# Transformer layer with convolution, sparse attention and routed experts

A Trainium2 kernel in raw Bass, and a series of changes to it. Each change is traced through the code, then its result is given.

The kernel runs one layer over T = 512 tokens in TB = 4 blocks of 128 rows: normalisation, projections, a convolution branch and a masked attention branch that are gated and merged, then a layer of routed experts. Each engine runs its own instruction stream: SP and Act start plain loads and stores, PE does matmuls and transposes, Act empties PSUM and applies table functions, DVE does elementwise work and routing, and Pool does powers, bias sums and the indirect DMAs. Large buffers such as `gates` and `conv_buf` are reused from phase to phase. In the expert loop Pool gathers the rows of tile t + 1 into `xg` while tile t is computed, and scatters `ys` to `y_dram`. Outside PE's in-order matmuls, order between instructions whose bytes overlap, on one engine or two, comes from counted semaphores.

## The inputs

The reference program's inputs, by name, type and shape:

~~~text
x: float32 [1, 512, 1024]
g_mix: float32 [1, 1024]
w_in: float32 [1, 1024, 4136]
conv_w: float32 [1, 31, 512]
conv_b: float32 [1, 512]
conv_ln_g: float32 [1, 512]
conv_ln_b: float32 [1, 512]
w_conv_out: float32 [1, 512, 1024]
w_attn_out: float32 [1, 512, 1024]
w_out: float32 [1, 1024, 1024]
rel_bias: float32 [32, 8]
g_ffn: float32 [1, 1024]
w_group_router: float32 [1, 1024, 4]
b_group_router: float32 [1, 4]
w_expert_router: float32 [1, 4, 1024, 8]
b_expert_router: float32 [1, 4, 8]
w_e_gate: float32 [1, 32, 1024, 256]
w_e_up: float32 [1, 32, 1024, 256]
w_e_down: float32 [1, 32, 256, 1024]
g_final: float32 [1024]
~~~

## The kernel

This version passes the check below. Parts that the changes do not touch are left out, as marked.

~~~python
from contextlib import ExitStack
import numpy as np
import concourse.bass as bass
from concourse import mybir
F32 = mybir.dt.float32
BF16 = mybir.dt.bfloat16
I32 = mybir.dt.int32
U32 = mybir.dt.uint32
ALU = mybir.AluOpType
ACT = mybir.ActivationFunctionType
AX = mybir.AxisListType.X
P = 128
BANK = 512
NEG = -3.0e38
MASKED = -1.0e30
EPS = 1e-6
CHUNK = 64
HEAD_DIM = 64
TOPK = 128
BIG_ROW = 4096
BUCKET_STARTS = [0, 1, 2, 3, 4, 5, 6, 7, 8, 12, 16, 23, 32, 46, 64, 91]
def bucket_runs(lowest, highest):
    ends = [s - 1 for s in BUCKET_STARTS[1:]] + [1 << 20]
    runs = []
    for k in range(15, -1, -1):
        runs.append((-ends[k], -max(BUCKET_STARTS[k], 1), 16 + k))
    for k in range(16):
        runs.append((BUCKET_STARTS[k], ends[k], k))
    clipped = [(max(a, lowest), min(b, highest), k) for a, b, k in runs]
    return [(a, b, k) for a, b, k in clipped if a <= b]
def spread(ap, axis, n):
    shape = list(ap.shape)
    shape.insert(axis, n)
    return ap.unsqueeze(axis).to_broadcast(shape)
def build(nc, x, g_mix, w_in, conv_w, conv_b, conv_ln_g, conv_ln_b, w_conv_out, w_attn_out, w_out,
          rel_bias, g_ffn, w_gr, b_gr, w_er, b_er, w_e_gate, w_e_up, w_e_down, g_final, out):
    _, T, D = x.shape
    TB = T // P
    KD = D // P
    C = conv_w.shape[2]
    CC = C // P
    TAPS = conv_w.shape[1]
    PAD = TAPS - 1
    H = rel_bias.shape[1]
    NG, EG = w_er.shape[1], w_er.shape[3]
    NE = NG * EG
    FF = w_e_gate.shape[3]
    SLOTS = 64
    PAIRS = NE // 2
    MAXT = 32
    assert PAIRS + (2 * T - PAIRS) // SLOTS < MAXT
    IH, ID = 8, 32
    LW = NG + NE
    GROUP = 4
# ... lines 55 to 57 left out
    NSMALL = ID + IH
    h2_dram = nc.dram_tensor("h2_rows", (T, D), F32).ap()
    y_dram = nc.dram_tensor("expert_rows", (2 * T, D), F32).ap()
    bias_dram = nc.dram_tensor("bias_by_distance", (H, P, 640), F32).ap()
    with ExitStack() as ctx:
        def sb(name, shape, dt=F32):
            return ctx.enter_context(nc.sbuf_tensor(name, shape, dt))
        def sem(name):
            return ctx.enter_context(nc.semaphore(name))
        bank = [ctx.enter_context(nc.psum_tensor(f"bank{i}", [P, BANK], F32)) for i in range(8)]
        REG = 2 * 3 * 2048
# ... lines 69 to 87 left out
        w_dn = [r[:, 8192:12288].rearrange("p (e j n) -> p e j n", e=2, j=2) for r in region]
        xr = sb("x_rows", [P, TB, D])
        gates = sb("gates", [P, 2 * KD, T])
        gA, gB = gates[:, 0:KD, :], gates[:, KD:2 * KD, :]
        h2row = gates[:, KD:2 * KD, :].rearrange("p k n -> p (k n)").rearrange("p (b n) -> p b n", b=TB)
        gflat = gates[:, :, :].rearrange("p k n -> p (k n)")
        xg = gflat[:, 0:1024]
        xTs = gflat[:, 1024:2048].rearrange("p (k n) -> p k n", k=KD)
        hid = gflat[:, 2048:2304]
        sil = gflat[:, 2304:2560]
        hidT = gflat[:, 2560:2816].rearrange("p (j n) -> p j n", j=2)
        ys = gflat[:, 2816:3840]
        yrow = gflat[:, 4096:8192].rearrange("p (u n) -> p u n", u=4)
        conv_buf = sb("conv_buf", [P, 2 * CC, T])
        yv, sT = conv_buf[:, 0:CC, :], conv_buf[:, CC:2 * CC, :]
        h2T = conv_buf
        qT = sb("qT", [P, CC, T])
        g_bc = qT[:, :, :].rearrange("p k n -> p (k n)").rearrange("p (u n) -> p u n", u=2)
# ... lines 106 to 115 left out
        MOFF = [0, 128, 384, 768]
# ... lines 117 to 124 left out
        rev = sb("rev", [P, EG])
        mhalf = sb("mhalf", [P, 1])
        cvrow = r1[0:TAPS + 3, 4096:4096 + C]
        cv = sb("cv", [P, CC, TAPS + 3])
# ... lines 129 to 132 left out
        wi = sb("wi", [P, TB, IH])
        ss = sb("ss", [P, 3, TB])
        rs = sb("rs", [P, 3, TB])
        m8 = sb("m8", [P, 8])
# ... lines 137 to 146 left out
        def piece(words):
            cut[0] += words
            return gluf[:, cut[0] - words:cut[0]]
# ... lines 150 to 160 left out
        cnt = sb("cnt", [P, NE])
        cnti = sb("cnti", [P, NE], I32)
        nseg = sb("nseg", [P, PAIRS])
        tend = sb("tend", [P, PAIRS])
        hib = sb("hib", [P, NE])
        tab = sb("tab", [P, PAIRS + 1], I32)
        posc = sb("posc", [P, 2 * TB])
        hic = sb("hic", [P, 2 * TB])
        posi = sb("posi", [P, 2 * TB], I32)
        loi = sb("loi", [P, 2 * TB], I32)
        segi = sb("segi", [P, 2 * TB], I32)
        hi = sb("hi", [P, 2 * TB])
        ohhi = piece(2 * TB * 64).rearrange("p (c n) -> p c n", c=2 * TB)
        ohlo = mask[:, 0:256].bitcast(BF16).rearrange("p (c n) -> p c n", c=2 * TB)
        ohv = mask[:, 256:768].bitcast(BF16).rearrange("p (c u n) -> p c u n", c=2 * TB, u=2)
        inv = sb("inv", [P, MAXT])
        dst = sb("dst", [P, MAXT])
        dsti = sb("dsti", [P, MAXT], I32)
        toki = sb("toki", [P, MAXT], I32)
        sidx = sb("sidx", [P, MAXT], U32)
        gidx = sb("gidx", [P, MAXT], U32)
        carrier = sb("carrier", [P, 2])
        gi1 = sb("gi1", [P, 1], U32)
        si1 = sb("si1", [P, 1], U32)
        wts = sb("wts", [P, 2, TB])
        ld_x = [sem(f"ld_x{b}") for b in range(TB)]
        ld_rows = sem("ld_rows")
        ld_gmix = sem("ld_gmix")
        ld_relb = sem("ld_relb")
        ld_win = [sem("ld_win0"), sem("ld_win1")]
        ld_small = sem("ld_small")
        ld_wco = sem("ld_wco")
        ld_wao = sem("ld_wao")
        ld_wout = sem("ld_wout")
        ld_router = sem("ld_router")
        ld_gbc = sem("ld_gbc")
        st_bias = sem("st_bias")
        ld_bias = sem("ld_bias")
        st_h2 = sem("st_h2")
        ld_gu = [sem("ld_gu0"), sem("ld_gu1")]
        ld_dn = [sem("ld_dn0"), sem("ld_dn1")]
        gather_done = sem("gather_done")
        scatter_done = sem("scatter_done")
        ld_y = [sem("ld_y0"), sem("ld_y1")]
        st_out = sem("st_out")
        names = """consts_ready ss_done var_ready rstd_ready h_ready cv_mm xt_mm xt_ev g_ready proj_mm proj_ev
            glu_done conv_step vt_mm vt_ev ix_mm ix_relu ix_acc mask_ready conv_ready ln_mm yc_ready sq_ready
            lnvar_ready lnrstd_ready z_ready silu_ready co_mm co_ev bm_ready qk_mm lg_done nm_ready ex_done
            p_ready pt_mm pt_ev pv_mm ot_ev ao_mm ao_ev merged wo_mm wo_ev h2_ready x2_mm x2_ev wr_ready
            rt_mm rt_ev exp_in exp_out m_ready rank_mm oh_ready tab_mm tab_ready gu_mm silu_g hid_ready
            hidT_mm hidT_ev y_mm yev_a yev_v xg_mm xtev_a xtev_v idx_copy y_add o_ready dve_chain pool_chain
            init_mem sumsq3""".split()
        S = {n: sem(n) for n in names}
# ... lines 214 to 219 left out
        def _(sp):
            for b in range(TB):
                sp.dma_start(xr[:, b, :], x[0, b * P:(b + 1) * P, :]).then_inc(ld_x[b], 16)
            for g in range(8):
                if g >= 2:
# ... lines 225 to 242 left out
            def load_pair(slot, pair):
                for e in range(2):
                    ex = pair * 2 + e
                    for m, w in enumerate((w_e_gate, w_e_up)):
                        sp.dma_start(w_gu[slot][:, e, m, :, :],
                                     w[0, bass.ds(ex, 1)].rearrange("a (p k) f -> p (a k) f", k=KD))\
                            .then_inc(ld_gu[slot], 16)
            def load_down(slot, pair):
                for e in range(2):
                    ex = pair * 2 + e
                    sp.dma_start(w_dn[slot][:, e, :, :],
                                 w_e_down[0, bass.ds(ex, 1)].rearrange("a (p j) n -> p (a j) n", j=2))\
                        .then_inc(ld_dn[slot], 16)
# ... lines 256 to 261 left out
            for b in range(TB):
                sp.wait_ge(S["h2_ready"], b + 1)
                sp.dma_start(h2_dram[b * P:(b + 1) * P, :], h2row[:, b, :]).then_inc(st_h2, 16)
            sp.wait_ge(S["tab_ready"], 1)
            with sp.Fori(1, PAIRS // 2) as i:
                for slot in range(2):
# ... lines 268 to 280 left out
            for b in range(TB):
                sp.wait_ge(S["o_ready"], b + 1)
                sp.dma_start(out[0, b * P:(b + 1) * P, :], xr[:, b, :]).then_inc(st_out, 16)
            sp.wait_ge(st_out, 16 * TB)
        @block.gpsimd
        def _(pool):
            g = nc.gpsimd
            done = [0]
            def link(ins):
                done[0] += 1
                ins.then_inc(S["pool_chain"], 1)
                pool.wait_ge(S["pool_chain"], done[0])
            g.memset(mhalf[:], -0.5)
            link(g.memset(ident[:], 0.0))
            link(g.affine_select(out=ident[:], in_=ident[:], compare_op=ALU.not_equal, fill=1.0, base=0,
# ... lines 296 to 299 left out
            g.memset(gdist[:], 0.0)
            g.memset(ones_b[:], 1.0).then_inc(S["consts_ready"], 1)
            pool.wait_ge(S["consts_ready"], 1)
            for b in range(TB):
                pool.wait_ge(S["var_ready"], b + 1)
                g.tensor_tensor(rs[:, 0, b:b + 1], ss[:, 0, b:b + 1], mhalf[:], ALU.pow)\
                    .then_inc(S["rstd_ready"], 1)
            g.affine_select(out=before[:], in_=ones_b[:], compare_op=ALU.is_gt, fill=0.0, base=0,
                            pattern=[[1, P]], channel_multiplier=-1)
            g.iota(iota64[:], pattern=[[1, 64]], base=0, channel_multiplier=0, allow_small_or_imprecise_dtypes=True)
            g.iota(part1[:], pattern=[[1, 1]], base=1, channel_multiplier=1, allow_small_or_imprecise_dtypes=True)
            g.iota(blkcode[:], pattern=[[T, 2], [P, TB]], base=0, channel_multiplier=0,
                   allow_small_or_imprecise_dtypes=True)
            g.iota(half32[:], pattern=[[0, PAIRS], [32, 2]], base=0, channel_multiplier=0,
                   allow_small_or_imprecise_dtypes=True)
            g.iota(rev[:], pattern=[[-1, EG]], base=EG, channel_multiplier=0, allow_small_or_imprecise_dtypes=True)
            link(g.memset(mask[:, 0:P], 0.0))
            g.memset(mask[0:CHUNK, CHUNK:P], MASKED).then_inc(S["consts_ready"], 1)
            pool.wait_ge(S["lnvar_ready"], 1)
            g.tensor_tensor(work[:], score[:], mhalf[:].to_broadcast([P, T]), ALU.pow).then_inc(S["lnrstd_ready"], 1)
            pool.wait_ge(ld_bias, 16)
            pool.wait_ge(S["consts_ready"], 2)
            for i, (b, gr) in enumerate(attn):
                n = P * (b + 1)
                if b and gr == 0:
                    pool.wait_ge(S["mask_ready"], b)
                for r in range(4):
                    at_ = 4 * i + r
                    if at_ >= 2:
                        pool.wait_ge(S["lg_done"], at_ - 1)
                    m0 = T - n
                    g.tensor_tensor(bm[:, at_ % 2, 0:n], bias[:, 4 * gr + r, m0:T], mask[:, MOFF[b]:MOFF[b] + n],
                                    ALU.add).then_inc(S["bm_ready"], 1)
            for b in range(TB):
                pool.wait_ge(S["var_ready"], TB + b + 1)
                g.tensor_tensor(rs[:, 1, b:b + 1], ss[:, 1, b:b + 1], mhalf[:], ALU.pow)\
                    .then_inc(S["rstd_ready"], 1)
            pool.wait_ge(S["merged"], KD)
            pool.wait_ge(S["wo_mm"], 2 * TB)
            g.memset(xg, 0.0).then_inc(S["init_mem"], 1)
            pool.wait_ge(S["init_mem"], 1)
            pool.wait_ge(st_h2, 16 * TB)
            pool.wait_ge(S["tab_ready"], 2)
            def hold(n):
                g.tensor_tensor(carrier[:, n:n + 1], mhalf[:], mhalf[:], ALU.add)
            last_token = pool.to_reg(T - 1)
            last_row = pool.to_reg(2 * T - 1)
            def gather(t):
                g.tensor_copy(gi1[:], gidx[:, bass.ds(t, 1)]).then_inc(S["idx_copy"], 1)
                pool.wait_ge(S["idx_copy"], 2 * t + 1)
                g.indirect_dma_start(out=xg, out_offset=None, in_=h2_dram,
                                     in_offset=bass.IndirectOffsetOnAxis(ap=gi1[:], axis=0),
                                     bounds_check=last_token, oob_is_err=False).then_inc(gather_done, 16)
            tiles = pool.value_load(tab[0:1, PAIRS:PAIRS + 1], min_val=PAIRS, max_val=MAXT - 1)
            gather(0)
            with pool.Fori(0, tiles) as t:
                pool.wait_ge(S["xg_mm"], 2 * t + 2)
                pool.wait_ge(gather_done, 16 * t + 16)
                pool.wait_ge(scatter_done, 16 * t)
                g.tensor_copy(si1[:], sidx[:, bass.ds(t, 1)]).then_inc(S["idx_copy"], 1)
                g.tensor_copy(gi1[:], gidx[:, bass.ds(t + 1, 1)]).then_inc(S["idx_copy"], 1)
                pool.wait_ge(S["idx_copy"], 2 * t + 3)
                hold(0)
                g.indirect_dma_start(out=xg, out_offset=None, in_=h2_dram,
                                     in_offset=bass.IndirectOffsetOnAxis(ap=gi1[:], axis=0),
                                     bounds_check=last_token, oob_is_err=False).then_inc(gather_done, 16)
                pool.wait_ge(S["yev_a"], t + 1)
                pool.wait_ge(S["yev_v"], t + 1)
                hold(1)
                g.indirect_dma_start(out=y_dram, out_offset=bass.IndirectOffsetOnAxis(ap=si1[:], axis=0),
                                     in_=ys, in_offset=None,
                                     bounds_check=last_row, oob_is_err=False).then_inc(scatter_done, 16)
            pool.wait_ge(gather_done, tiles * 16 + 16)
            for b in range(TB):
                pool.wait_ge(S["var_ready"], 2 * TB + b + 1)
                g.tensor_tensor(rs[:, 2, b:b + 1], ss[:, 2, b:b + 1], mhalf[:], ALU.pow)\
                    .then_inc(S["rstd_ready"], 1)
        @block.tensor
        def _(pe):
            mm = nc.tensor.matmul
            tr = nc.tensor.transpose
            pe.wait_ge(S["consts_ready"], 1)
            pe.wait_ge(ld_rows, 64)
            for c in range(CC):
                last = tr(bank[0][:, c * (TAPS + 3):(c + 1) * (TAPS + 3)], cvrow[:, c * P:(c + 1) * P],
                          ident[0:TAPS + 3, 0:TAPS + 3])
            last.then_inc(S["cv_mm"], 1)
            def transpose_rows(rows, ready, mm_sem, ev_sem, n0):
                for b in range(TB):
                    pe.wait_ge(ready, n0 + b + 1)
                    view = rows[:, b, :].rearrange("p (q k) -> p k q", k=KD)
                    for kh in range(2):
                        n = 2 * b + kh
                        if n >= 2:
                            pe.wait_ge(ev_sem, n - 1)
                        for kk in range(4):
                            last = tr(bank[6 + n % 2][:, kk * P:(kk + 1) * P], view[:, 4 * kh + kk, :], ident[:])
                        last.then_inc(mm_sem, 1)
            transpose_rows(hrow, S["h_ready"], S["xt_mm"], S["xt_ev"], 0)
            pe.wait_ge(S["xt_ev"], 2 * TB)
            def project(j, parity, w):
                pe.wait_ge(S["proj_ev"], j)
                m = w.shape[2]
                for k in range(KD):
                    last = mm(bank[parity][0:m, :], w[:, k, :], hT[:, k, :], start=(k == 0), stop=(k == KD - 1))
                last.then_inc(S["proj_mm"], 1)
# ... lines 406 to 453 left out
            def logits(i):
                b, gr = attn[i]
                n = P * (b + 1)
                for r in range(4):
                    h = 4 * gr + r
                    lo = HEAD_DIM * (h % 2)
                    if i:
                        pe.wait_ge(S["lg_done"], 4 * (i - 1) + r + 1)
                    mm(bank[2 + r][:, 0:n], qT[lo:lo + HEAD_DIM, h // 2, b * P:(b + 1) * P],
                       kT[lo:lo + HEAD_DIM, gr, 0:n], start=True, stop=True).then_inc(S["qk_mm"], 1)
# ... lines 464 to 530 left out
            def transpose_tile(t):
                pe.wait_ge(gather_done, 16 * t + 16)
                view = xg.rearrange("p (q k) -> p k q", k=KD)
                for kh in range(2):
                    for kk in range(4):
                        last = tr(bank[6 + kh][:, kk * P:(kk + 1) * P], view[:, 4 * kh + kk, :], ident[:])
                    last.then_inc(S["xg_mm"], 1)
# ... lines 538 to 568 left out
                                              w_dn[slot][:, e, j, n * BANK:(n + 1) * BANK],
                                              start=(j == 0), stop=(j == 1))
                            last.then_inc(S["y_mm"], 1)
        @block.scalar
        def _(act):
            a = nc.scalar.activation
            act.dma_start(cvrow[0:TAPS, :], conv_w[0]).then_inc(ld_rows, 16)
            act.dma_start(cvrow[TAPS:TAPS + 1, :], conv_b).then_inc(ld_rows, 16)
            act.dma_start(cvrow[TAPS + 1:TAPS + 2, :], conv_ln_g).then_inc(ld_rows, 16)
            act.dma_start(cvrow[TAPS + 2:TAPS + 3, :], conv_ln_b).then_inc(ld_rows, 16)
            act.dma_start(gmix[:], g_mix[0].rearrange("(p k) -> p k", k=KD)).then_inc(ld_gmix, 16)
            with nc.allow_non_contiguous_dma(reason="32 x 8 values"):
                act.dma_start(relbT[:], rel_bias.rearrange("k h -> h k")).then_inc(ld_relb, 16)
            act.dma_start(wsm, w_in2[:, :, KI0:GATE0]).then_inc(ld_small, 16)
            act.dma_start(wr_g[:], w_gr[0].rearrange("(p k) g -> p k g", k=KD)).then_inc(ld_router, 16)
            act.dma_start(wr_e[:], w_er[0].rearrange("g (p k) e -> p g (k e)", k=KD)).then_inc(ld_router, 16)
            act.dma_start(br[:, 0:NG], b_gr.to_broadcast([P, NG])).then_inc(ld_router, 16)
            act.dma_start(br[:, NG:LW], b_er.rearrange("a g e -> a (g e)").to_broadcast([P, NE]))\
                .then_inc(ld_router, 16)
            for b in range(TB):
                act.wait_ge(ld_x[b], 16)
                a(gflat[:, b * D:(b + 1) * D], xr[:, b, :], ACT.Square, accum_out=ss[:, 0, b:b + 1])\
                    .then_inc(S["ss_done"], 1)
            act.wait_ge(S["cv_mm"], 1)
            a(cv[:, :, :].rearrange("p c n -> p (c n)"), bank[0][:, 0:CC * (TAPS + 3)], ACT.Copy)\
                .then_inc(S["proj_ev"], 1)
            for j in range(4):
                act.wait_ge(S["proj_mm"], j + 1)
                a(glu[:, j, PAD:PAD + T], bank[j % 2][:], ACT.Copy).then_inc(S["proj_ev"], 1)
            for c in range(4):
                act.wait_ge(S["proj_mm"], 5 + c)
                if c >= 2:
                    act.wait_ge(S["glu_done"], c - 1)
                a(sig[:, c % 2, :], bank[c % 2][:], ACT.Sigmoid).then_inc(S["proj_ev"], 1)
            for j in range(4):
                act.wait_ge(S["proj_mm"], 9 + j)
                a(qT[:, j, :], bank[j % 2][:], ACT.Copy, scale=HEAD_DIM ** -0.5).then_inc(S["proj_ev"], 1)
            act.wait_ge(S["proj_mm"], 13)
            for gr in range(2):
                for lo in range(2):
                    last = a(kT[64 * lo:64 * lo + 64, gr, :], bank[0][64 * gr:64 * gr + 64, :], ACT.Copy)
            last.then_inc(S["proj_ev"], 1)
            act.wait_ge(S["proj_mm"], 14)
# ... lines 612 to 632 left out
            with act.Fori(0, 2) as i:
                for q in range(8):
                    act.wait_ge(S["proj_mm"], 8 * i + (18 + q))
                    a(gflat[:, bass.ds((8 * i + q) * T, T)], bank[(q + 1) % 2][:], ACT.Sigmoid)\
                        .then_inc(S["proj_ev"], 1)
            for c in range(CC):
                act.wait_ge(S["yc_ready"], c + 1)
                a(sT[:, c, :], yv[:, c, :], ACT.Square).then_inc(S["sq_ready"], 1)
            for c in range(CC):
                act.wait_ge(S["z_ready"], c + 1)
                a(sT[:, c, :], yv[:, c, :], ACT.Silu, scale=cv[:, c, TAPS + 1:TAPS + 2],
                  bias=cv[:, c, TAPS + 2:TAPS + 3]).then_inc(S["silu_ready"], 1)
            def exps(i):
                n = P * (attn[i][0] + 1)
                act.wait_ge(S["nm_ready"], i + 1)
                for r in range(4):
                    last = a(prob[i % 2][:, r, 0:n], prob[i % 2][:, r, 0:n], ACT.Exp, bias=nm[:, i % 2, r:r + 1],
                             accum_out=sm[:, i % 2, r:r + 1])
                last.then_inc(S["ex_done"], 1)
            exps(0)
            for i, (b, gr) in enumerate(attn):
                if i:
                    act.wait_ge(S["pv_mm"], i)
                for s in range(b + 1):
                    n = tiles_before[i] + s
                    act.wait_ge(S["pt_mm"], n + 1)
                    a(pT[:, s, :, :].rearrange("p r n -> p (r n)"), bank[6 + n % 2][:], ACT.Copy)\
                        .then_inc(S["pt_ev"], 1)
                if i + 1 < len(attn):
                    exps(i + 1)
            for b in range(TB):
                act.wait_ge(S["wo_ev"], 2 * b + 2)
                a(conv_buf[:, 2 * b:2 * b + 2, :].rearrange("p k n -> p (k n)"), xr[:, b, :], ACT.Square,
                  accum_out=ss[:, 1, b:b + 1]).then_inc(S["ss_done"], 1)
            act.wait_ge(S["ss_done"], 2 * TB)
            for n in range(2 * TB):
                act.wait_ge(S["x2_mm"], n + 1)
                b, kh = n // 2, n % 2
                a(h2T[:, 4 * kh:4 * kh + 4, b * P:(b + 1) * P],
                  bank[6 + n % 2][:].rearrange("p (k n) -> p k n", k=4), ACT.Copy).then_inc(S["x2_ev"], 1)
            act.wait_ge(S["rt_mm"], 1)
            a(lgT, bank[0][0:LW, :], ACT.Copy).then_inc(S["rt_ev"], 1)
            act.wait_ge(S["exp_in"], 1)
            a(gw[:, 1, :, 0:NG], gw[:, 0, :, 0:NG], ACT.Exp).then_inc(S["exp_out"], 1)
            act.wait_ge(S["exp_in"], 2)
            a(gs[:, 8, :], gs[:, 7, :], ACT.Exp).then_inc(S["exp_out"], 1)
            act.wait_ge(S["tab_ready"], 1)
            act.wait_ge(S["wo_mm"], 2 * TB)
            def rows_T(t):
                act.wait_ge(S["xg_mm"], 2 * t + 1)
                a(xTs[:, 0:4, :].rearrange("p k n -> p (k n)"), bank[6][:], ACT.Copy).then_inc(S["xtev_a"], 1)
            tiles = act.value_load(tab[0:1, PAIRS:PAIRS + 1], min_val=PAIRS, max_val=MAXT - 1)
            rows_T(0)
            with act.Fori(0, tiles) as t:
                act.wait_ge(S["gu_mm"], t + 1)
                act.wait_ge(S["hid_ready"], t)
                a(sil, bank[0][:, 0:FF], ACT.Silu).then_inc(S["silu_g"], 1)
                rows_T(t + 1)
                act.wait_ge(S["y_mm"], 2 * t + 2)
                act.wait_ge(scatter_done, 16 * t)
                a(ys[:, BANK:2 * BANK], bank[3][:], ACT.Copy).then_inc(S["yev_a"], 1)
            for b in range(TB):
                act.wait_ge(S["y_add"], 2 * b + 2)
                a(conv_buf[:, 2 * b:2 * b + 2, :].rearrange("p k n -> p (k n)"), xr[:, b, :], ACT.Square,
                  accum_out=ss[:, 2, b:b + 1]).then_inc(S["ss_done"], 1)
        @block.vector
        def _(dve):
            v = nc.vector
            done = [0]
            def link(ins):
                done[0] += 1
                ins.then_inc(S["dve_chain"], 1)
                dve.wait_ge(S["dve_chain"], done[0])
            def mean_square(which, b):
                dve.wait_ge(S["ss_done"], TB * which + b + 1)
                v.tensor_scalar(ss[:, which, b:b + 1], ss[:, which, b:b + 1], 1.0 / D, EPS, ALU.mult, ALU.add)\
                    .then_inc(S["var_ready"], 1)
                dve.wait_ge(S["rstd_ready"], TB * which + b + 1)
            dve.wait_ge(ld_gmix, 16)
            def hT_out(n):
                dve.wait_ge(S["xt_mm"], n + 1)
                b, kh = n // 2, n % 2
                v.tensor_tensor(hT[:, 4 * kh:4 * kh + 4, b * P:(b + 1) * P],
                                bank[6 + n % 2][:].rearrange("p (k n) -> p k n", k=4),
                                spread(gmix[:, 4 * kh:4 * kh + 4], 2, P), ALU.mult).then_inc(S["xt_ev"], 1)
            for b in range(TB):
                mean_square(0, b)
                v.tensor_scalar(hrow[:, b, :], xr[:, b, :], rs[:, 0, b:b + 1], None, ALU.mult)\
                    .then_inc(S["h_ready"], 1)
                if b:
# ... lines 723 to 726 left out
            dve.wait_ge(ld_relb, 16)
            dve.wait_ge(S["consts_ready"], 1)
            for lo, hi_, k in bucket_runs(-(P - 1), T - 1):
                last = v.tensor_copy(gdist[:, T - 1 - hi_:T - lo], relbT[:, k:k + 1].to_broadcast([H, hi_ - lo + 1]))
# ... lines 731 to 736 left out
            TAPU = 3
            for c0 in range(0, CC, 2):
                base = c0 // 2 * 2 * TAPS
                for c in (c0, c0 + 1):
                    v.tensor_scalar(yv[:, c, :], glu[:, c, 0:T], cv[:, c, 0:1], cv[:, c, TAPS:TAPS + 1],
                                    ALU.mult, ALU.add).then_inc(S["conv_step"], 1)
                with dve.Fori(0, (TAPS - 1) // TAPU) as i:
                    for u in range(TAPU):
                        for c in (c0, c0 + 1):
                            dve.wait_ge(S["conv_step"], i * (2 * TAPU) + (base + 2 * u + (c - c0) + 1))
                            v.scalar_tensor_tensor(yv[:, c, :], glu[:, c, bass.ds(i * TAPU + (u + 1), T)],
                                                   cv[:, c, bass.ds(i * TAPU + (u + 1), 1)], yv[:, c, :],
                                                   ALU.mult, ALU.add).then_inc(S["conv_step"], 1)
            dve.wait_ge(S["conv_step"], CC * TAPS)
            link(v.memset(m8[:], 0.0))
            v.memset(m8[:], 0.0).then_inc(S["conv_ready"], 1)
            dve.wait_ge(S["conv_ready"], 1)
            for b in range(1, TB):
                n = P * (b + 1)
                dve.wait_ge(S["vt_ev"], 2)
                for h in range(IH):
# ... lines 758 to 762 left out
                    else:
                        link(v.scalar_tensor_tensor(score[:, 0:n], r1[:, o:o + n], w, score[:, 0:n],
                                                    ALU.mult, ALU.add))
                link(v.memset(score[0:CHUNK, n - CHUNK:n], NEG))
                src = score
# ... lines 768 to 775 left out
            for c in range(CC):
                v.scalar_tensor_tensor(yv[:, c, :], bank[6][:], -1.0 / C, yv[:, c, :], ALU.mult, ALU.add)\
                    .then_inc(S["yc_ready"], 1)
            dve.wait_ge(S["ln_mm"], 2)
            dve.wait_ge(S["mask_ready"], TB - 1)
            v.tensor_scalar(score[:], bank[7][:], 1.0 / C, EPS, ALU.mult, ALU.add).then_inc(S["lnvar_ready"], 1)
            dve.wait_ge(S["lnrstd_ready"], 1)
            for c in range(CC):
# ... lines 784 to 787 left out
            def logits_out(i):
                n = P * (attn[i][0] + 1)
                if i >= 2:
                    dve.wait_ge(S["pt_mm"], tiles_before[i - 1])
                for r in range(4):
                    dve.wait_ge(S["qk_mm"], 4 * i + r + 1)
                    dve.wait_ge(S["bm_ready"], 4 * i + r + 1)
                    v.tensor_tensor_reduce(out=prob[i % 2][:, r, 0:n], in0=bank[2 + r][:, 0:n],
                                           in1=bm[:, r % 2, 0:n], scale=1.0, scalar=NEG, op0=ALU.add, op1=ALU.max,
                                           accum_out=mx[:, i % 2, r:r + 1]).then_inc(S["lg_done"], 1)
                dve.wait_ge(S["lg_done"], 4 * i + 4)
                v.tensor_scalar(nm[:, i % 2, :], mx[:, i % 2, :], -1.0, None, ALU.mult).then_inc(S["nm_ready"], 1)
            def outputs_out(i):
                b, gr = attn[i]
                dve.wait_ge(S["pv_mm"], i + 1)
                v.tensor_copy(oT[:, 2 * gr:2 * gr + 2, b * P:(b + 1) * P],
                              bank[i % 2][:, 0:2 * P].rearrange("p (j n) -> p j n", j=2)).then_inc(S["ot_ev"], 1)
# ... lines 805 to 818 left out
            for n in range(KD):
                dve.wait_ge(S["ao_mm"], n + 1)
                v.tensor_tensor(gB[:, n, :], gB[:, n, :], bank[n % 2][:], ALU.mult).then_inc(S["ao_ev"], 1)
                dve.wait_ge(S["ao_ev"], n + 1)
                v.tensor_tensor(gA[:, n, :], gA[:, n, :], gB[:, n, :], ALU.add).then_inc(S["merged"], 1)
            dve.wait_ge(ld_router, 64)
            v.tensor_copy(wr[:, :, 0:NG], wr_g[:])
# ... lines 826 to 830 left out
            def residual(b):
                for hf in range(2):
                    m = 2 * b + hf
                    dve.wait_ge(S["wo_mm"], m + 1)
                    v.tensor_tensor(xr[:, b, hf * BANK:(hf + 1) * BANK], xr[:, b, hf * BANK:(hf + 1) * BANK],
                                    bank[2 + m % 4][:], ALU.add).then_inc(S["wo_ev"], 1)
            residual(0)
            for b in range(TB):
                if b + 1 < TB:
                    residual(b + 1)
                mean_square(1, b)
                v.scalar_tensor_tensor(h2row[:, b, :], xr[:, b, :], rs[:, 1, b:b + 1], g_bc[:, 0, :],
                                       ALU.mult, ALU.mult).then_inc(S["h2_ready"], 1)
            dve.wait_ge(S["rt_mm"], 2)
            link(v.tensor_tensor(lg, bank[1][:, 0:TB * LW].rearrange("p (b n) -> p b n", b=TB),
                                 spread(br[:], 1, TB), ALU.add))
            dve.wait_ge(S["consts_ready"], 2)
            def first_max(val, d, mxo, eqw, one, n):
                link(v.tensor_reduce(mxo, val, AX, ALU.max))
                link(v.tensor_tensor(d, val, spread(mxo, 2, n), ALU.subtract))
                link(v.scalar_tensor_tensor(eqw, d, 0.0, spread(rev[:, EG - n:EG], 1, TB), ALU.is_equal, ALU.mult))
                link(v.tensor_reduce(gs[:, 0, :], eqw, AX, ALU.max))
                link(v.tensor_tensor(one, eqw, spread(gs[:, 0, :], 2, n), ALU.is_equal))
# ... lines 854 to 856 left out
            link(v.tensor_tensor(e4, lg[:, :, NG:LW].rearrange("p b (g e) -> p b g e", g=NG),
                                 spread(oneg, 3, EG), ALU.mult))
            link(v.tensor_reduce(gw[:, 4, :, :], e4[:, :, :, :].rearrange("p b g e -> p b e g"), AX, ALU.add))
            first_max(gw[:, 4, :, :], gw[:, 5, :, :], gs[:, 2, :], gw[:, 6, :, :], gw[:, 7, :, :], EG)
            link(v.scalar_tensor_tensor(gw[:, 8, :, :], gw[:, 7, :, :], NEG, gw[:, 4, :, :], ALU.mult, ALU.add))
            first_max(gw[:, 8, :, :], gw[:, 9, :, :], gs[:, 3, :], gw[:, 10, :, :], gw[:, 11, :, :], EG)
            v.tensor_tensor(gs[:, 7, :], gs[:, 3, :], gs[:, 2, :], ALU.subtract).then_inc(S["exp_in"], 1)
            for c, one in enumerate((gw[:, 7, :, :], gw[:, 11, :, :])):
                link(v.tensor_tensor(Mf[:, c, :, :].rearrange("p b (g e) -> p b g e", g=NG),
                                     spread(oneg, 3, EG), spread(one, 2, NG), ALU.mult))
            link(v.tensor_tensor(Mb, Mf[:, 0, :, :], Mf[:, 1, :, :], ALU.add))
            link(v.memset(Mpre[:, 0, :], 0.0))
            for b in range(1, TB):
                link(v.tensor_tensor(Mpre[:, b, :], Mpre[:, b - 1, :], Mb[:, b - 1, :], ALU.add))
            v.tensor_tensor(Mtot, Mpre[:, TB - 1, :], Mb[:, TB - 1, :], ALU.add).then_inc(S["m_ready"], 1)
            dve.wait_ge(S["exp_out"], 2)
            link(v.tensor_reduce(gs[:, 4, :], gw[:, 1, :, 0:NG], AX, ALU.add))
            link(v.tensor_scalar(gs[:, 5, :], gs[:, 8, :], 1.0, None, ALU.add))
            link(v.tensor_tensor(gs[:, 6, :], gs[:, 4, :], gs[:, 5, :], ALU.mult))
            link(v.reciprocal(wts[:, 0, :], gs[:, 6, :]))
            link(v.tensor_tensor(wts[:, 1, :], wts[:, 0, :], gs[:, 8, :], ALU.mult))
            dve.wait_ge(S["rank_mm"], 1)
            link(v.tensor_scalar(cnti[:], bank[3][:, 0:NE], float(SLOTS - 1), None, ALU.add))
            link(v.tensor_scalar(cnti[:], cnti[:], 6, None, ALU.arith_shift_right))
            link(v.tensor_copy(cnt[:], cnti[:]))
            pairs = cnt[:].rearrange("p (q e) -> p q e", e=2)
            link(v.tensor_reduce(nseg[:], pairs, AX, ALU.max))
            link(v.tensor_scalar(nseg[:], nseg[:], 1.0, None, ALU.max))
            link(v.tensor_tensor_scan(tend[:], ones[:, 0:PAIRS], nseg[:], 0.0, ALU.mult, ALU.add))
            link(v.memset(tab[:, 0:1], 0))
            v.tensor_copy(tab[:, 1:PAIRS + 1], tend[:]).then_inc(S["tab_ready"], 1)
            link(v.tensor_tensor(nseg[:], tend[:], nseg[:], ALU.subtract))
            link(v.tensor_tensor(hib[:].rearrange("p (q e) -> p q e", e=2), spread(nseg[:], 2, 2),
# ... lines 890 to 913 left out
            link(v.tensor_tensor(sidx[:], dst[:], inv[:], ALU.add))
            v.tensor_tensor(gidx[:], toki[:], inv[:], ALU.add).then_inc(S["tab_ready"], 1)
            def rows_T(t):
                dve.wait_ge(S["xg_mm"], 2 * t + 2)
                v.tensor_copy(xTs[:, 4:8, :].rearrange("p k n -> p (k n)"), bank[7][:]).then_inc(S["xtev_v"], 1)
            dve.wait_ge(S["tab_ready"], 2)
            tiles = dve.value_load(tab[0:1, PAIRS:PAIRS + 1], min_val=PAIRS, max_val=MAXT - 1)
            rows_T(0)
# ... lines 922 to 932 left out
            for b in range(TB):
                dve.wait_ge(ld_y[b % 2], 32 * (b // 2) + 32)
                for c in range(2):
                    v.scalar_tensor_tensor(xr[:, b, :], yrow[:, 2 * (b % 2) + c, :], wts[:, c, b:b + 1], xr[:, b, :],
                                           ALU.mult, ALU.add).then_inc(S["y_add"], 1)
                    dve.wait_ge(S["y_add"], 2 * b + c + 1)
            for b in range(TB):
# ... lines 940 to 942 left out
_INS = ["x", "g_mix", "w_in", "conv_w", "conv_b", "conv_ln_g", "conv_ln_b", "w_conv_out", "w_attn_out", "w_out",
        "rel_bias", "g_ffn", "w_group_router", "b_group_router", "w_expert_router", "b_expert_router",
        "w_e_gate", "w_e_up", "w_e_down", "g_final"]
def kernel(**inputs):
# ... lines 947 to 950 left out
    for name in _INS:
        a = np.ascontiguousarray(inputs[name])
        arrays[f"in_{name}"] = a
        args.append(nc.dram_tensor(f"in_{name}", a.shape, mybir.dt.from_np(a.dtype), kind="ExternalInput").ap())
    shape = tuple(inputs["x"].shape)
    args.append(nc.dram_tensor("out_0", shape, F32, kind="ExternalOutput").ap())
# ... lines 957 to 960 left out
~~~

## The check

Each version is built for the chip and then run in the instruction-level simulator with its race detector on. The run must end, and the outputs must be finite and agree with the reference within bounds. A version can fail by a data race (a PSUM bank conflict among them), a semaphore race, a deadlock, NaN or inf, wrong values, a read of memory that it has not written, or a refusal by the build. The simulator fills memory that was never written with NaN and refuses most reads of bytes that still belong to an earlier tile.

## Change 1, to the kernel above

~~~diff
--- before.py
+++ after.py
@@ -179,7 +179,7 @@
         toki = sb("toki", [P, MAXT], I32)
         sidx = sb("sidx", [P, MAXT], U32)
         gidx = sb("gidx", [P, MAXT], U32)
-        carrier = sb("carrier", [P, 2])
+        carrier = sb("carrier", [P, 1])
         gi1 = sb("gi1", [P, 1], U32)
         si1 = sb("si1", [P, 1], U32)
         wts = sb("wts", [P, 2, TB])
@@ -340,8 +340,8 @@
             pool.wait_ge(S["init_mem"], 1)
             pool.wait_ge(st_h2, 16 * TB)
             pool.wait_ge(S["tab_ready"], 2)
-            def hold(n):
-                g.tensor_tensor(carrier[:, n:n + 1], mhalf[:], mhalf[:], ALU.add)
+            def hold():
+                g.tensor_tensor(carrier[:], mhalf[:], mhalf[:], ALU.add)
             last_token = pool.to_reg(T - 1)
             last_row = pool.to_reg(2 * T - 1)
             def gather(t):
@@ -359,13 +359,13 @@
                 g.tensor_copy(si1[:], sidx[:, bass.ds(t, 1)]).then_inc(S["idx_copy"], 1)
                 g.tensor_copy(gi1[:], gidx[:, bass.ds(t + 1, 1)]).then_inc(S["idx_copy"], 1)
                 pool.wait_ge(S["idx_copy"], 2 * t + 3)
-                hold(0)
+                hold()
                 g.indirect_dma_start(out=xg, out_offset=None, in_=h2_dram,
                                      in_offset=bass.IndirectOffsetOnAxis(ap=gi1[:], axis=0),
                                      bounds_check=last_token, oob_is_err=False).then_inc(gather_done, 16)
                 pool.wait_ge(S["yev_a"], t + 1)
                 pool.wait_ge(S["yev_v"], t + 1)
-                hold(1)
+                hold()
                 g.indirect_dma_start(out=y_dram, out_offset=bass.IndirectOffsetOnAxis(ap=si1[:], axis=0),
                                      in_=ys, in_offset=None,
                                      bounds_check=last_row, oob_is_err=False).then_inc(scatter_done, 16)
~~~

The change narrows carrier from two columns to one and drops the argument of hold, so that both calls in the Pool loop write the same column. Two things are to be checked: whether successive writes of carrier are ordered, within one pass and from one pass to the next, and whether each hold still stands between the waits before it and the indirect DMA after it.

`hold()` writes `carrier[:]` and has no `then_inc`, so no semaphore counts its completion. From pass to pass there is an order. The first `hold()` of pass t + 1 stands behind `idx_copy` at 2t + 5, which needs that pass's own two copies, queued after both holds of pass t. The Trainium skill's TensorE page calls GPSIMD strict FIFO per Q7 core, so those holds are finished.

Within a pass, `pool.wait_ge(S["idx_copy"], 2 * t + 3)` counts 1 + 2(t + 1) copies, all in front of the first `hold()`. The waits before the second name `yev_a` and `yev_v`. `yev_a` reaches back to the gather through `rows_T(t + 1)`, but `gather_done` reports the gather's data, not the end of the `hold()` ahead of it. Already in pass 0 two writes of the single column have no order.

Each call still stands between its waits and its DMA, so the second place holds. Both writes store -1.0, so a chip would keep the same bytes; the race detector's rule is what breaks.

Verdict: it fails with a data race.

Result: the version failed with a data race.

~~~text
RaceCondition: Single-core race (core 0)
WRITE(carrier) without proper synchronization with prior op WRITE(carrier) which is Pool instruction #70, but this WRITE is only synchronized with Pool instructions through #69.
Prior Instruction I-385 :  PL TensorTensor wait:S[idx_copy]>=R[Pool_tmp_382] out=[dt.float32@carrier_set:[[1, 128], [1, 1]]] in=[dt.float32@mhalf_set:[[1, 128], [1, 1]], dt.float32@mhalf_set:[[1, 128], [1, 1]]] op=AluOpType.add 
Current Instruction I-389 :  PL TensorTensor wait:S[yev_v]>=R[Pool_tmp_376] out=[dt.float32@carrier_set:[[1, 128], [1, 1]]] in=[dt.float32@mhalf_set:[[1, 128], [1, 1]], dt.float32@mhalf_set:[[1, 128], [1, 1]]] op=AluOpType.add 
~~~

## Change 2, to the kernel above

~~~diff
--- before.py
+++ after.py
@@ -318,7 +318,6 @@
             pool.wait_ge(S["lnvar_ready"], 1)
             g.tensor_tensor(work[:], score[:], mhalf[:].to_broadcast([P, T]), ALU.pow).then_inc(S["lnrstd_ready"], 1)
             pool.wait_ge(ld_bias, 16)
-            pool.wait_ge(S["consts_ready"], 2)
             for i, (b, gr) in enumerate(attn):
                 n = P * (b + 1)
                 if b and gr == 0:
~~~

The change removes Pool's wait for consts_ready to reach 2, which stood after the wait on ld_bias and before the loop that fills bm. Two things are to be checked: whether the memset of mask[0:CHUNK, CHUNK:P] has landed before the first tensor_tensor into bm reads it, and whether the mask reads of later blocks are ordered behind their writes by mask_ready.

`g.memset(mask[0:CHUNK, CHUNK:P], MASKED).then_inc(S["consts_ready"], 1)` raises `consts_ready` from 1 to 2. The zero fill before it is waited for inside `link`; this one is not. For b = 0, n is 128 and `MOFF[0]` is 0, so the add into `bm` reads columns 0 to 127, including columns 64 to 127 of partitions 0 to 63 that this memset writes.

Pool's waits in between are `lnvar_ready` and `ld_bias`. DVE raises `lnvar_ready` well before its own line `dve.wait_ge(S["consts_ready"], 2)`, and `ld_bias` counts a DMA. `if b and gr == 0` is false for b = 0, and `at_ >= 2` is false for the first add. The read therefore has no wait on the memset's completion, and queue position does not supply one.

Blocks 1 to 3 read from offsets 128, 384 and 768, behind `pool.wait_ge(S["mask_ready"], b)`, which is unchanged. Each Q7 core reads partitions it wrote itself, so the cross-core stale read in the Trainium skill's GPSIMD page is not at stake; the unordered access is a race under the check.

Verdict: it fails with a data race.

Result: the version failed with a data race.

~~~text
RaceCondition: Single-core race (core 0)
READ(mask) without proper synchronization with prior op WRITE(mask) which is Pool instruction #27, but this READ is only synchronized with Pool instructions through #26.
Prior Instruction I-254 :  PL Memset wait:S[pool_chain]>=3 out=[dt.float32@mask_set+64:[[1280, 64], [1, 64]]] mode=Const constant=4048155338  update:S[consts_ready]++1
Current Instruction I-258 :  PL TensorTensor wait:S[ld_bias]>=16 out=[dt.float32@region1_set+11264:[[12288, 128], [1, 128]]] in=[dt.float32@region1_set+384:[[12288, 128], [1, 128]], dt.float32@mask_set:[[1280, 128], [1, 128]]] op=AluOpType.add  update:S[bm_ready]++1
~~~

## Change 3, to the kernel above

~~~diff
--- before.py
+++ after.py
@@ -365,7 +365,7 @@
                                      bounds_check=last_token, oob_is_err=False).then_inc(gather_done, 16)
                 pool.wait_ge(S["yev_a"], t + 1)
                 pool.wait_ge(S["yev_v"], t + 1)
-                hold(1)
+                pool.wait_ge(S["tab_ready"], 2)
                 g.indirect_dma_start(out=y_dram, out_offset=bass.IndirectOffsetOnAxis(ap=si1[:], axis=0),
                                      in_=ys, in_offset=None,
                                      bounds_check=last_row, oob_is_err=False).then_inc(scatter_done, 16)
@@ -587,7 +587,7 @@
                 .then_inc(ld_router, 16)
             for b in range(TB):
                 act.wait_ge(ld_x[b], 16)
-                a(gflat[:, b * D:(b + 1) * D], xr[:, b, :], ACT.Square, accum_out=ss[:, 0, b:b + 1])\
+                a(gflat[:, (b % 2) * D:(b % 2 + 1) * D], xr[:, b, :], ACT.Square, accum_out=ss[:, 0, b:b + 1])\
                     .then_inc(S["ss_done"], 1)
             act.wait_ge(S["cv_mm"], 1)
             a(cv[:, :, :].rearrange("p c n -> p (c n)"), bank[0][:, 0:CC * (TAPS + 3)], ACT.Copy)\
~~~

The change replaces hold(1) before the scatter with a wait for tab_ready to reach 2, and makes the first Square passes alternate between two D-wide slices of gflat. Two things are to be checked: whether the scatter reads ys only after yev_a and yev_v reach t + 1, and whether the Square writes of blocks b and b + 2 to one slice are ordered.

The scatter is issued from Pool behind `pool.wait_ge(S["yev_a"], t + 1)` and `pool.wait_ge(S["yev_v"], t + 1)`, and both lines remain. The Trainium skill's DMA page says a semaphore wait happens on the issuing sequencer before dispatch, so the scatter starts after both. `tab_ready` reached 2 before the loop, so the new wait passes at once. `si1` is covered by `idx_copy` at 2t + 3. The first place holds.

D is 1024, and `(b % 2) * D` sends blocks 0 and 2 both to words 0 to 1023 of `gflat`. Before the Square of block 2, Act waits only on `ld_x[0]` to `ld_x[2]`, raised by SP loads of `xr` that SP issues at its start without a wait. Each Square raises `ss_done`, but Act reaches block 2 without waiting on it; in this phase DVE's `mean_square` waits on it. Nothing tells Act that the Square of block 0 has completed.

The second write of that slice therefore races with the first. The statistics go to separate columns `ss[:, 0, b:b + 1]`, so their values would survive on a chip; the detector's rule is broken.

Verdict: it fails with a data race.

Result: the version failed with a data race.

~~~text
RaceCondition: Single-core race (core 0)
WRITE(gates) without proper synchronization with prior op WRITE(gates) which is Activation instruction #12, but this WRITE is only synchronized with Activation instructions through #0.
Prior Instruction I-1416 : ACT Activation wait:S[ld_x0]>=16 out=[dt.float32@gates_set:[[8192, 128], [1, 1024]], dt.float32@ss_set:[[12, 128], [1, 1]]] in=[dt.float32@x_rows_set:[[4096, 128], [1, 1024]], 0, 1, 0] func=ActivationFunctionType.Square  update:S[ss_done]++1
Current Instruction I-1420 : ACT Activation wait:S[ld_x2]>=16 out=[dt.float32@gates_set:[[8192, 128], [1, 1024]], dt.float32@ss_set+2:[[12, 128], [1, 1]]] in=[dt.float32@x_rows_set+2048:[[4096, 128], [1, 1024]], 0, 1, 0] func=ActivationFunctionType.Square  update:S[ss_done]++1
~~~

## Change 4, to the kernel above

~~~diff
--- before.py
+++ after.py
@@ -347,6 +347,7 @@
             def gather(t):
                 g.tensor_copy(gi1[:], gidx[:, bass.ds(t, 1)]).then_inc(S["idx_copy"], 1)
                 pool.wait_ge(S["idx_copy"], 2 * t + 1)
+                pool.wait_ge(st_h2, 16 * TB)
                 g.indirect_dma_start(out=xg, out_offset=None, in_=h2_dram,
                                      in_offset=bass.IndirectOffsetOnAxis(ap=gi1[:], axis=0),
                                      bounds_check=last_token, oob_is_err=False).then_inc(gather_done, 16)
@@ -359,7 +360,7 @@
                 g.tensor_copy(si1[:], sidx[:, bass.ds(t, 1)]).then_inc(S["idx_copy"], 1)
                 g.tensor_copy(gi1[:], gidx[:, bass.ds(t + 1, 1)]).then_inc(S["idx_copy"], 1)
                 pool.wait_ge(S["idx_copy"], 2 * t + 3)
-                hold(0)
+                pool.wait_ge(st_h2, 16 * TB)
                 g.indirect_dma_start(out=xg, out_offset=None, in_=h2_dram,
                                      in_offset=bass.IndirectOffsetOnAxis(ap=gi1[:], axis=0),
                                      bounds_check=last_token, oob_is_err=False).then_inc(gather_done, 16)
~~~

The change adds a wait for st_h2 to reach 16 * TB before the indirect DMA in gather, and puts the same wait in place of hold(0) in the Pool loop. Two things are to be checked: whether the loop's gather reads gi1 only after its tensor_copy has landed, and whether that gather overwrites xg only after xg_mm reaches 2 * t + 2.

`gather(0)` raises `idx_copy` to 1, and each pass adds 2: the copy into `si1` and the copy into `gi1`. After the copies of pass t the highest possible count is 1 + 2(t + 1) = 2t + 3, exactly what `pool.wait_ge(S["idx_copy"], 2 * t + 3)` demands, so both have completed. That line still precedes the gather, and the Trainium skill's DMA page places such a wait on the issuing sequencer before dispatch. The indices have landed.

`transpose_tile(t)` raises `xg_mm` twice, on the last transpose of each half, and PE matmuls complete in program order. `pool.wait_ge(S["xg_mm"], 2 * t + 2)` thus covers every read of `xg` for tile t. Tile t + 1 cannot raise the count early, since it waits for `gather_done` at 16t + 32, which needs this very gather.

The new waits name 16 * 4 = 64, the full sum of four stores, already reached before the first gather, so they cannot block. `hold(0)` wrote only `carrier[:, 0:1]`, which is no operand of the gather.

Verdict: it passes the check.

Result: the version passed the check.

## Change 5, to the kernel above

~~~diff
--- before.py
+++ after.py
@@ -662,9 +662,8 @@
                     exps(i + 1)
             for b in range(TB):
                 act.wait_ge(S["wo_ev"], 2 * b + 2)
-                a(conv_buf[:, 2 * b:2 * b + 2, :].rearrange("p k n -> p (k n)"), xr[:, b, :], ACT.Square,
+                a(conv_buf[:, 2 * (b % 2):2 * (b % 2) + 2, :].rearrange("p k n -> p (k n)"), xr[:, b, :], ACT.Square,
                   accum_out=ss[:, 1, b:b + 1]).then_inc(S["ss_done"], 1)
-            act.wait_ge(S["ss_done"], 2 * TB)
             for n in range(2 * TB):
                 act.wait_ge(S["x2_mm"], n + 1)
                 b, kh = n // 2, n % 2
@@ -693,7 +692,7 @@
                 a(ys[:, BANK:2 * BANK], bank[3][:], ACT.Copy).then_inc(S["yev_a"], 1)
             for b in range(TB):
                 act.wait_ge(S["y_add"], 2 * b + 2)
-                a(conv_buf[:, 2 * b:2 * b + 2, :].rearrange("p k n -> p (k n)"), xr[:, b, :], ACT.Square,
+                a(conv_buf[:, 2 * (b % 2):2 * (b % 2) + 2, :].rearrange("p k n -> p (k n)"), xr[:, b, :], ACT.Square,
                   accum_out=ss[:, 2, b:b + 1]).then_inc(S["ss_done"], 1)
         @block.vector
         def _(dve):
~~~

The change makes the second and third sets of Square passes alternate between two slices of conv_buf, and removes the Scalar engine's wait for ss_done to reach 2 * TB. Two things are to be checked: whether the Square writes of blocks b and b + 2 to one slice are ordered, and whether the h2T copies overwrite conv_buf only after the Square writes there are complete.

In the second set, block 2 waits for `wo_ev` at 6, raised by `residual(2)`. DVE issues that call after `mean_square(1, 0)` has waited for `ss_done` at 5, so the Square of block 0 is complete. Block 3 waits for 8, behind `mean_square(1, 1)` and `ss_done` at 6, so Square 1 is complete. Both shared slices are ordered here. The third set waits on `y_add`, which counts DVE additions and not Squares; it stands behind Act's tile loop, so the following place is met first.

`h2T` is `conv_buf`. The copy for n = 0 fills rows 0 to 3, columns 0 to 127; the Square of block 2 now writes rows 0 and 1. That copy waits for `x2_mm` at 1, the first half of block 0, whose `h2row` rests on `ss_done` at 5. Act's earlier wait for `wo_ev` at 8 extends its knowledge to Square 1 only.

The removed line demanded `ss_done` at 8, all four Squares. Without it the copy and the Square of block 2 write the same words with no order.

Verdict: it fails with a data race.

Result: the version failed with a data race.

~~~text
RaceCondition: Single-core race (core 0)
WRITE(conv_buf) without proper synchronization with prior op WRITE(conv_buf) which is Activation instruction #145, but this WRITE is only synchronized with Activation instructions through #144.
Prior Instruction I-1732 : ACT Activation wait:S[wo_ev]>=6 out=[dt.float32@conv_buf_set:[[4096, 128], [1, 1024]], dt.float32@ss_set+6:[[12, 128], [1, 1]]] in=[dt.float32@x_rows_set+2048:[[4096, 128], [1, 1024]], 0, 1, 0] func=ActivationFunctionType.Square  update:S[ss_done]++1
Current Instruction I-1736 : ACT Activation wait:S[x2_mm]>=1 out=[dt.float32@conv_buf_set:[[4096, 128], [512, 4], [1, 128]]] in=[dt.float32@bank6_set:[[512, 128], [1, 512]], 0, 1, 0] func=ActivationFunctionType.Copy  update:S[x2_ev]++1
~~~
